# A change to a kernel

A Trainium2 kernel in Tile. Each change is traced through the code before it is run; then its result is given, and at the end why.

## The inputs

From the reference program:

~~~python
D_MODEL = 2048
BATCH = 1
SEQ = 256
DEPTH = 2
N_A_LAYERS = DEPTH // 2
N_B_LAYERS = DEPTH - N_A_LAYERS
SSD_EXPAND = 2
SSD_D_INNER = SSD_EXPAND * D_MODEL
SSD_HEAD_DIM = 64
SSD_N_HEADS = SSD_D_INNER // SSD_HEAD_DIM
SSD_N_GROUPS = 8
SSD_HEADS_PER_GROUP = SSD_N_HEADS // SSD_N_GROUPS
SSD_D_STATE = 128
SSD_CONV_W = 4
SSD_CHUNK = 256
SSD_BC_DIM = SSD_N_GROUPS * SSD_D_STATE
SSD_CONV_DIM = SSD_D_INNER + 2 * SSD_BC_DIM
SSD_IN_DIM = SSD_D_INNER + SSD_CONV_DIM + SSD_N_HEADS
DIL_PATTERNS = ((128, 1), (512, 4), (2048, 16))
DIL_N_GROUPS = len(DIL_PATTERNS)
DIL_HEADS = 8
DIL_HEAD_DIM = 128
DIL_Q_WIDTH = DIL_N_GROUPS * DIL_HEADS * DIL_HEAD_DIM
DIL_OUT_WIDTH = DIL_HEADS * DIL_HEAD_DIM
DIL_IN_DIM = DIL_Q_WIDTH + DIL_OUT_WIDTH
DIL_KV_DIM = 2 * DIL_Q_WIDTH
DIL_BLOCK = 128
DEEPNORM_ALPHA = (2 * DEPTH) ** 0.25
DEEPNORM_BETA = (8 * DEPTH) ** -0.25
LN_EPS = 1e-5
RMS_EPS = 1e-5
kernel_name = "hybrid_yoco_ssd_dilated_alibi_deepnorm"
def setup_inputs(seed: int = 0) -> dict:
    key = jax.random.key(seed)
    ks = jax.random.split(key, 20)
    f32 = jnp.float32
    nA, nB, D = N_A_LAYERS, N_B_LAYERS, D_MODEL
    nrm = lambda k, shp, sc: jax.random.normal(k, shp, f32) * sc
    dt0 = jnp.exp(jax.random.uniform(ks[8], (nA, SSD_N_HEADS), f32,
                                     np.log(1e-3), np.log(1e-1)))
    return {
        "x": nrm(ks[0], (BATCH, SEQ, D), 1.0),
        "c": nrm(ks[1], (BATCH, D), 1.0),
        "ada_w": nrm(ks[2], (DEPTH, D, 3 * D), 0.1 * D ** -0.5),
        "ada_b": nrm(ks[3], (DEPTH, 3 * D), 0.01),
        "ln_g": 1.0 + nrm(ks[4], (DEPTH, D), 0.01),
        "ln_b": nrm(ks[5], (DEPTH, D), 0.01),
        "a_in_w": nrm(ks[6], (nA, D, SSD_IN_DIM), D ** -0.5),
        "a_conv_w": nrm(ks[7], (nA, SSD_CONV_W, SSD_CONV_DIM), SSD_CONV_W ** -0.5),
        "a_conv_b": nrm(ks[9], (nA, SSD_CONV_DIM), 0.01),
        "a_dt_bias": dt0 + jnp.log(-jnp.expm1(-dt0)),
        "a_A_log": jnp.log(jax.random.uniform(ks[10], (nA, SSD_N_HEADS), f32, 1.0, 16.0)),
        "a_D": 1.0 + nrm(ks[11], (nA, SSD_N_HEADS), 0.01),
        "a_norm_g": 1.0 + nrm(ks[12], (nA, SSD_D_INNER), 0.01),
        "a_out_w": nrm(ks[13], (nA, SSD_D_INNER, D), DEEPNORM_BETA * SSD_D_INNER ** -0.5),
        "kv_w": nrm(ks[14], (D, DIL_KV_DIM), D ** -0.5),
        "b_in_w": nrm(ks[15], (nB, D, DIL_IN_DIM), D ** -0.5),
        "b_out_w": nrm(ks[16], (nB, DIL_OUT_WIDTH, D), DEEPNORM_BETA * DIL_OUT_WIDTH ** -0.5),
    }
def setup_inputs(seed=0):
    import zlib
    import numpy as np
    out = dict(_drawn_inputs(seed))
    spreads = {}
    factors = {'ada_b': 6.572, 'ln_g': 4.032, 'ln_b': 3.886, 'a_conv_b': 8.0, 'a_D': 8.0, 'a_norm_g': 8.0}
    for name, (base, spread) in spreads.items():
        noise = np.random.default_rng([zlib.crc32(name.encode()), seed]).standard_normal(out[name].shape)
        drawn = base * np.exp(spread * noise) if base else spread * noise
        out[name] = __import__('jax').numpy.asarray(drawn.astype(out[name].dtype))
    for name, factor in factors.items():
        out[name] = (out[name] * factor).astype(out[name].dtype)
    return out
~~~

## The kernel

This version passes the check below. Parts that the changes do not touch are left out, as marked.

~~~python
import heapq
import random
from contextlib import ExitStack
import numpy as np
import concourse.bass as bass
import concourse.tile as tile
from concourse import mybir
from concourse._compat import with_exitstack
F32 = mybir.dt.float32
F32R = mybir.dt.float32r
I32 = mybir.dt.int32
AF = mybir.ActivationFunctionType
ALU = mybir.AluOpType
AX = mybir.AxisListType
PSUM = bass.MemoryType.PSUM
DRAM = bass.MemoryType.DRAM
P = 128
L = 256
D = 2048
KT = D // P
DI = 4096
G = 8
HPG = 8
NH = 64
H = 8
NG = 3
ALPHA = 4.0 ** 0.25
EPS = 1e-5
SCALE = 128.0 ** -0.5
NEG = -1.0e30
SLOPES = [2.0 ** (-8.0 * n / 24.0) for n in range(1, 25)]
_SIZES = [("adab", 2 * 3 * 16), ("convw", 48 * 4), ("convb", 48), ("normg", 32),
# ... lines 33 to 37 left out
NPAR = _o
CI, CC, CB, CT, CM, NCONST = 0, 128, 144, 240, 368, 624
NKEY = 768
WSUB = [("bc", g) for g in (2, 4, 6)]
CD, CA, NBIAS = 0, NKEY, 2 * NKEY
PINS = []
LATE = 3
BYACT = ((0, 1), ())
class Halves:
    def __init__(self, tiles):
        self.tiles = tiles
    def __getitem__(self, i):
        return self.tiles[i[1] // 8][(i[0], i[1] % 8) + i[2:]]
HELD, NOPEN, AFTER = 4, 4, 1
@with_exitstack
def trunk(ctx, tc, xT, x, ada0, crow, par, cst, bias, lnrow, ada, wdt, win, wsub, wout, wkv, wk, wbin, wbout, out):
    nc = tc.nc
    del PINS[:]
    V, S, T = nc.vector, nc.scalar, nc.tensor
    cons = ctx.enter_context(tc.tile_pool(name="cons", bufs=1))
    wp = ctx.enter_context(tc.tile_pool(name="wp", bufs=3))
    act = ctx.enter_context(tc.tile_pool(name="act", bufs=1))
    sm = ctx.enter_context(tc.tile_pool(name="sm", bufs=2))
    dr = ctx.enter_context(tc.tile_pool(name="dr", bufs=2, space=DRAM))
    mm = ctx.enter_context(tc.tile_pool(name="mm", bufs=4, space=PSUM))
    aux = None
    def bcast(dst, src, off=0):
        nc.sync.dma_start(dst, bass.AP(tensor=src.tensor, offset=src.offset + off,
                                       ap=[[0, P], [1, dst.shape[-1]]]))
    cb_ = cons.tile([P, D], F32, name="cb_")
    NB = OFF["adab"][1]
    prm = cons.tile([P, NPAR - NB], F32, name="prm")
    cc = cons.tile([P, NCONST], F32, name="cc")
    cons.tile([P, 16], F32, name="pad")
    def pv(name):
        a, b = OFF[name]
        return prm[:, a - NB:b - NB]
# ... lines 75 to 77 left out
    ones = cons.tile([P, P], F32, name="ones")
    V.memset(ones, 1.0)
    def parts(width, n):
        return [slice(width // n * i, width // n * i + width // n) for i in range(n)]
    noted = {}
    def note(what, m):
        noted.setdefault(what, []).append(m.ins.name)
    def load_piece(src, n=1):
        raw = wp.tile([P, 1024], F32, name="raw", bufs=6)
        for c_ in parts(1024, n):
            m = nc.sync.dma_start(raw[:, c_], src[:, c_])
            note("half" if n > 1 else "piece", m)
        return raw
    def split(raw, into=None, n=1):
        hi, lo = into or [wp.tile([P, 1024], F32R, name=n_, bufs=4) for n_ in ("whi", "wlo")]
        for c_ in parts(1024, n):
            a = S.activation(hi[:, c_], raw[:, c_], AF.Copy)
            m = V.tensor_tensor(lo[:, c_], raw[:, c_], hi[:, c_].bitcast(F32), op=ALU.subtract)
            if n > 1:
                note("low", m)
                note("high", a)
        return hi.rearrange("p (k n) -> p k n", k=2), lo.rearrange("p (k n) -> p k n", k=2)
    def stir(to, n, after=None):
        for i in range(n):
            m = T.matmul(to, ones, ones, start=True, stop=True)
            if after is not None and i == 0:
                PINS.append((m.ins.name, after.ins.name))
    jobs = []
    def background(n, every=1):
        state[0] += n
        while state[0] >= every and jobs:
            state[0] -= every
            jobs.pop(0)()
    state, recent = [0], [None]
    def cm_piece(src, q, ps, ahi, alo, k0=0, k1=KT, raw=None, n=1):
        hi, lo = split(load_piece(src[q]) if raw is None else raw, n=n)
        for k in range(2):
# ... lines 115 to 124 left out
    def acc_pair(pool=None):
        return [(pool or mm).tile([P, 2, L], F32, name="acc") for _ in range(2)]
    def cm_part(part, ps, w, k, kt, both, high, first):
        hi, lo = w
        for n in range(2):
            c_ = slice(n * P, n * P + P)
            if part == "hi":
                T.matmul(ps[n], hi[:, k, c_], both[:, kt], start=first, stop=False, skip_group_check=True)
            else:
                T.matmul(ps[n][:, 0, :], lo[:, k, c_], high[:, kt, :], start=first, stop=False, skip_group_check=True)
    def split4(raw):
        return [t.rearrange("p k n -> p (k n)").rearrange("p (k n) -> p k n", k=4) for t in split(raw)]
    def sides(i):
        return ("lo", "hi") if i % 2 else ("hi", "lo")
    def cm_wide(src, both, high, rate=(0, 1), k0=0):
        ps = acc_pair()
        for q in range(k0 // 4, KT // 4):
            w = split4(load_piece(src[q]))
            for part in sides(q - k0 // 4):
                for k in range(4):
                    cm_part(part, ps, w, k, 4 * q + k, both, high, part == "hi" and 4 * q + k == k0)
            background(*rate)
        return ps
    def join(ps, dst):
        for n in range(2):
            S.activation(dst[:, n, :], ps[n][:, 1, :], AF.Copy)
            V.tensor_tensor(dst[:, n, :], ps[n][:, 0, :], dst[:, n, :], op=ALU.add)
    def cm_join(src, dst, rate=(0, 1)):
        join(cm_wide(src, xp, xhi, rate), dst)
    def tiles(ps):
        return [ps[n // 2][:, n % 2, :] for n in range(4)]
    def tm_piece(src, q, ps, ahi, alo, k0=0, k1=KT, raw=None, n=1):
        tm_mults(q, split(load_piece(src[q]) if raw is None else raw, n=n), ps, ahi, alo, k0, k1, range(2))
    def tm_mults(q, w, ps, ahi, alo, k0, k1, blocks):
        hi, lo = w
        for k in range(2):
            kt = 2 * q + k
            for b in blocks:
                h_, l_ = ahi(kt)[:, b * P:b * P + P], alo(kt)[:, b * P:b * P + P]
                begin = T.matmul(ps[b], h_, hi[:, k, :], start=kt == k0, stop=False)
                T.matmul(ps[b], h_, lo[:, k, :], start=False, stop=False)
                end = T.matmul(ps[b], l_, hi[:, k, :], start=False, stop=kt == k1 - 1)
        recent[0] = begin
        return end
    def tm_pair():
        return [mm.tile([P, 512], F32, name="acc") for _ in range(2)]
    def tm_chunk(src, ahi, alo, nk=KT, rate=(0, 1), k0=0, pre=None, keep=()):
        ps = tm_pair()
        n = nk // 2 - len(keep)
# ... lines 174 to 183 left out
    def split_act(dst_hi, dst_lo, val, hi_engine=None):
        S.activation(dst_hi, val, AF.Copy)
        V.tensor_tensor(dst_lo, val, dst_hi.bitcast(F32), op=ALU.subtract)
    sm.tile([P, 84], F32, name="pad", bufs=1)
    magic = cons.tile([P, 2], I32, name="magic")
    V.memset(magic, 0x5F3759DF)
    def rsqrt(v, tag):
        y = sm.tile(list(v.shape), F32, name=tag + "y")
        sh = sm.tile(list(v.shape), I32, name=tag + "s")
        V.tensor_scalar(sh, v.bitcast(I32), 1, None, op0=ALU.logical_shift_right)
        V.tensor_tensor(y.bitcast(I32), magic[:, :v.shape[1]], sh, op=ALU.subtract)
        t = sm.tile(list(v.shape), F32, name=tag + "t")
        for _ in range(3):
            V.tensor_tensor(t, y, y, op=ALU.mult)
            V.scalar_tensor_tensor(t, t, -0.5, v, op0=ALU.mult, op1=ALU.mult)
            V.scalar_tensor_tensor(y, t, 1.5, y, op0=ALU.add, op1=ALU.mult)
        return y
    KIND = ("shift", "scale", "gate")
    mod = [cons.tile([P, KT, 3], F32, name=f"mod{i}") for i in range(2)]
    gated = [dr.tile([D], F32, name=f"gated{i}", bufs=1) for i in range(2)]
    adab = cc[:, CB:CT].rearrange("p (i k j) -> p i k j", i=2, j=3)
    def shift(i, kt):
        return mod[i][:, kt, 0:1]
    def scale(i, kt):
        return mod[i][:, kt, 1:2]
    def ada_load(pool, layer, kind, ct):
        raw = pool.tile([P, D], F32, name="araw", bufs=2)
        for c_ in ada_loads(layer, kind, ct):
            m = nc.sync.dma_start(raw[:, c_], ada[layer, KIND.index(kind), ct][:, c_])
            note((kind, ct, layer), m)
        return raw
    def ada_parts(layer, kind, ct):
        if layer or kind == "gate" or ct > 1:
            return [slice(0, D)]
        return [slice(768 * i, 768 * i + 768) for i in range(2)] if ct else [slice(0, 512), slice(512, 1024), slice(1024, 1280)]
    def ada_loads(layer, kind, ct):
        return [slice(0, 1024)] if layer == ct == 0 and kind != "gate" else ada_parts(layer, kind, ct)
# ... lines 221 to 238 left out
    def ada_sums(ct, n):
        return mod[ct][:, :2 * n + 2, 2].rearrange("p (j i) -> p j i", j=2)
    def ada_bias(layer, kts, kinds):
        m = mod[layer][:, kts, kinds]
        V.tensor_tensor(m, m, adab[:, layer, kts, kinds], op=ALU.add)
    def gate_out(layer):
        ada_bias(layer, slice(0, KT), slice(2, 3))
        pt = aux.tile([P, 512], F32, name="aux")[:KT, :P]
        T.transpose(pt, mod[layer][:, :, 2], ident)
        row = sm.tile([KT, P], F32, name="row", bufs=1)
        V.tensor_copy(row, pt)
        nc.sync.dma_start(gated[layer].rearrange("(k p) -> k p", p=P), row)
    def queue(pool, cols):
        loaded = [ada_load(pool, *cols[0])]
        def step(i):
            raw = loaded.pop(0)
            if i + 1 < len(cols):
                loaded.append(ada_load(pool, *cols[i + 1]))
            ada_dot(*cols[i], raw)
        jobs.extend(lambda i=i: step(i) for i in range(len(cols)))
    def drain():
        while jobs:
            jobs.pop(0)()
    def high_low():
        t = [act.tile([P, KT // 2, 2, L], F32R, name=f"act{i}") for i in range(2)]
        return Halves(t), Halves([x[:, :, 0, :] for x in t]), Halves([x[:, :, 1, :] for x in t])
    hp, hhi, hlo = high_low()
    with ExitStack() as cA:
        pa = cA.enter_context(tc.tile_pool(name="pa", bufs=1))
        y = [pa.tile([P, 2, 512], F32, name=f"y{g}") for g in range(G)]
        def as_cm(t):
            return t.rearrange("p b n -> p (b n)").rearrange("p (i l) -> p i l", i=4)
        dtT = pa.tile([P, 2, NH], F32, name="dtT")
        vv = pa.tile([P, 128], F32, name="vv")
        cumT = pa.tile([P, 2, NH], F32, name="cumT")
        dec = pa.tile([P, 2, NH], F32, name="dec")
        cumd = dr.tile([64, L], F32, name="cumd", bufs=1)
        with ExitStack() as cS:
            wp1 = cS.enter_context(tc.tile_pool(name="wp1", bufs=2))
            p0 = cS.enter_context(tc.tile_pool(name="p0", bufs=2))
            szt = [p0.tile([P, 2, 512], F32, name="sz") for _ in range(2)]
            begun = {("z", 0): (win[12], 6, szt[0]), ("z", 1): (win[13], 4, szt[1]),
                     ("xs", 1): (win[5], 4, y[1]), ("bc", 2): (win[1], 4, as_cm(y[2])),
                     ("z", 2): (win[14], 14, y[3]), ("bc", 4): (win[2], 12, as_cm(y[5])), ("z", 4): (win[16], 6, y[6]),
                     ("z", 3): (win[15], 12, y[4]), ("z", 6): (win[18], 10, p0.tile([P, 2, 512], F32, name="z6", bufs=1)),
                     ("z", 5): (win[17], 8, y[7])}
            bc, sz = {}, dict(enumerate(szt))
            def conv(ps, ct, dst):
                w = pv("convw")[:, 4 * ct:4 * ct + 4]
                acc = p0.tile([P, L], F32, name="cacc", bufs=3)
                S.activation(acc, ps, AF.Identity, bias=pv("convb")[:, ct:ct + 1], scale=w[:, 3:4])
                for j in (2, 1, 0):
                    o = 3 - j
                    V.scalar_tensor_tensor(acc[:, o:], ps[:, :L - o], w[:, j:j + 1], acc[:, o:],
                                           op0=ALU.mult, op1=ALU.add)
                S.activation(dst, acc, AF.Silu)
            def bc_conv(g, t):
                for i in range(2):
                    bc[g + i] = p0.tile([P, 2, L], F32, name="bcm", bufs=3)
                    conv(t[2 * i], 32 + g + i, bc[g + i][:, 0, :])
                    conv(t[2 * i + 1], 40 + g + i, bc[g + i][:, 1, :])
            def xs_conv(g, ps):
                w = p0.tile([P, 4, 512], F32, name="crow", bufs=1)
                rows = crow.offset + g * 5 * 512
                nc.sync.dma_start(w, bass.AP(tensor=crow.tensor, offset=rows, ap=[[0, P], [512, 4], [1, 512]]))
                taps = []
                for b in range(2):
                    taps.append([p0.tile([P, 512], F32, name=f"tap{j}", bufs=2) for j in range(3)])
                    for j in range(3):
                        V.tensor_tensor(taps[b][j], ps[b], w[:, j, :], op=ALU.mult)
                    V.tensor_tensor(y[g][:, b, :], ps[b], w[:, 3, :], op=ALU.mult)
                def add(dst, src):
                    nc.gpsimd.dma_start(dst, src, accum_op=ALU.add)
                for b in range(2):
                    for j in (2, 1, 0):
                        o = 3 - j
                        add(y[g][o:, b, :], taps[b][j][:P - o])
                        if b:
                            add(y[g][:o, b, :], taps[0][j][P - o:])
                    add(y[g][:, b, :], bass.AP(tensor=crow.tensor, offset=rows + 4 * 512, ap=[[0, P], [1, 512]]))
                S.activation(y[g], y[g], AF.Silu)
            def hh_(kt):
                return hhi[:, kt, :]
            def hl_(kt):
                return hlo[:, kt, :]
            def product(kind, g, pre=None):
                src, k0, part = begun.get((kind, g), (None, 0, None))
                if src is None:
                    src = win[{"bc": g // 2, "xs": 4 + g, "z": 12 + g}[kind]]
                if kind == "xs":
                    ps = tm_chunk(src, hh_, hl_, rate=R, k0=k0)
                    if part is not None:
                        for b in range(2):
# ... lines 332 to 335 left out
                if kind == "z":
                    ps = tm_chunk(src, hh_, hl_, rate=R, k0=k0, pre=pre)
                    if g not in sz:
                        sz[g] = p0.tile([P, 2, 512], F32, name="sz")
# ... lines 340 to 345 left out
                for w in range(2):
                    ps = cm_wide(wsub[2 * WSUB.index((kind, g)) + w], hp, hhi, rate=R, k0=k0)
                    for n in range(2):
                        if part is None:
                            t.append(p0.tile([P, L], F32, name="ct", bufs=4))
# ... lines 351 to 357 left out
            with ExitStack() as c0:
                pe = c0.enter_context(tc.tile_pool(name="pe", bufs=2))
                ex = c0.enter_context(tc.tile_pool(name="ex", bufs=4, space=PSUM))
# ... lines 361 to 363 left out
                def fetch():
                    i = len(raws)
                    if i < len(cols):
                        raws.append(ada_load((wp1, pe)[i // 2 % 2], *cols[i]))
                def fetch_x(kt):
                    xts[kt // 2] = pe.tile([P, 2, L], F32, name="xt")
                    for i in ((0, 1), (1, 2)) if kt == 0 else ((0, 2),):
                        note("x", nc.sync.dma_start(xts[kt // 2][:, slice(*i), :], xT[:, kt + i[0]:kt + i[1], :]))
                def h_step():
                    _, kind, kt = cols[h_step.i]
# ... lines 374 to 381 left out
                    if kind == "shift":
                        if kt > 1:
                            ada_bias(0, slice(kt, kt + 1), slice(0, 2))
                        t = pe.tile([P, L], F32, name="htmp")
# ... lines 386 to 391 left out
                        late.append(lambda: note("hlo", V.tensor_tensor(hlo[:, kt, :], t, hhi[:, kt, :].bitcast(F32),
                                                                        op=ALU.subtract)))
# ... lines 394 to 412 left out
                def fetch_piece():
                    if len(pieces) < len(order):
                        k, q, _ = order[len(pieces)]
                        pieces.append(load_piece(source[k][q], 2 if len(pieces) < 4 else 1))
# ... lines 417 to 419 left out
                rest = flat[1][:, :512].rearrange("p (j n) -> p j n", j=2)
                note("first", nc.sync.dma_start(cc[:, :CT], cst[:, :CT]))
                fetch()
                fetch()
                for i in range(2):
                    note("first", nc.sync.dma_start(flat[i], ada0[:, 1024 * i:1024 * i + 1024]))
                cs = cc[:, CC:CB]
                S.activation(cs, cs, AF.Silu)
                stir(first[1][1][:, 0, :P], 4)
                def spread(i, k0=0, k1=4):
                    pc = mm.tile([P, 512], F32, name="acc")
                    for k in range(k0, k1):
                        m = T.matmul(pc[:, k * P:k * P + P], cs[:, 4 * i + k:4 * i + k + 1].to_broadcast([P, P]), ident,
                                     start=True, stop=True)
                    c_ = slice(512 * i + P * k0, 512 * i + P * k1)
                    note("cb", S.activation(cb_[:, c_], pc[:, P * k0:P * k1], AF.Copy))
                    return m
# ... lines 437 to 439 left out
                def last_dots(ct):
                    n = len(cw[ct])
                    for k in range(n):
                        for j in range(2):
                            yield T.matmul(first[1 - ct][0][:, j, :64], cw[ct][k][:, j * P:j * P + P],
                                           cs[:, 16 - n + k:17 - n + k].to_broadcast([P, 64]),
                                           start=k == j == 0, stop=k == n - 1, skip_group_check=True)
                dots0 = list(last_dots(0))
                PINS.append((dots0[0].ins.name, m.ins.name))
                for m in (spread(2, 2, 4), spread(3)):
                    PINS.append((m.ins.name, dots0[-1].ins.name))
                fetch_x(0)
                V.tensor_scalar(adab[:, :, :, 1:3], adab[:, :, :, 1:3], 1.0, None, op0=ALU.add)
                note("first", nc.sync.dma_start(flat[2], ada0[:, 2048:]))
                dots1 = list(last_dots(1))
                fetch_piece()
# ... lines 456 to 464 left out
                def dt_product(raw):
                    raw = raw.rearrange("p (k n) -> p k n", n=NH)
                    pd = mm.tile([P, 2, L], F32, name="acc")
                    w = [wp.tile([P, 1024], F32R, name=n_, bufs=4).rearrange("p (k j n) -> p k j n", j=2, n=NH) for n_ in ("whi", "wlo")]
# ... lines 469 to 471 left out
                        V.tensor_tensor(w[i][:, :, 1, :], r, hi.bitcast(F32), op=ALU.subtract)
                    for kt in range(KT):
                        T.matmul(pd, w[kt // 8][:, kt % 8], hp[:, kt], start=kt == 0, stop=kt == KT - 1)
                    row = pe.tile([P, L + NH], F32, name="dtrow", bufs=1)
                    pairs = row[:, L:]
                    V.tensor_tensor(pairs, ident[:, :NH], ident[:, NH:], op=ALU.add)
                    S.activation(row[:, :L], pd[:, 0], AF.Identity, bias=pv("dtb"))
                    V.tensor_tensor(row[:NH, :L], pd[:NH, 1], row[:NH, :L], op=ALU.add)
                    pt = mm.tile([P, 2, L], F32, name="acc")[:, 0, :128]
                    for b in range(2):
                        T.matmul(pt[:, NH * b:NH * b + NH], row[:, b * P:b * P + P], pairs, start=True, stop=True)
                    V.tensor_copy(vv, pt)
                begin, done = {}, set()
                for i, (k, q, ends) in enumerate(order):
                    fetch_piece()
                    if i == 16:
                        note("later", nc.sync.dma_start(prm, par[:, NB:]))
                    if i == 20:
                        note("later", nc.sync.dma_start(cc[:, CT:], cst[:, CT:]))
                    if k == "dt":
                        dt_product(pieces[i])
# ... lines 493 to 500 left out
                    else:
                        cm_piece(source[k], q, pss[k], hhi, hlo, k0=k0, k1=k1, raw=pieces[i], n=2 if i < 4 else 1)
                    if ends:
                        del begin[k]
# ... lines 505 to 513 left out
                    while late and h_step.i % 4 == 0:
                        late.pop()()
                f, half, low, dots = noted["first"], noted["half"], noted["low"], noted[("dot", 1)]
                loads = f[:1] + noted[("scale", 0, 0)] + f[1:2] + noted[("shift", 0, 0)] + f[2:3] + noted["x"][:1] + half[:6:2] + noted["x"][1:2] + f[3:] + half[6:7] + \
                    noted[("scale", 1, 0)] + noted[("shift", 1, 0)] + half[1::2] + \
                    noted["piece"][:2] + noted[("scale", 2, 0)] + noted["piece"][2:3] + noted[("shift", 2, 0)] + noted["x"][2:3] + \
                    noted["piece"][3:4] + noted[("scale", 3, 0)] + noted[("shift", 3, 0)]
                PINS.extend((b, a, 0) for a, b in zip(loads, loads[1:]))
                PINS.append((dots1[0].ins.name, noted["product"][LATE]))
                dot = noted[("dot", 0)]
                line = dot[:2] + dot[3:5] + dot[2:3] + dot[5:] + low[0:4:2] + noted["hlo"][:1] + low[4:5] + dots[:2] + low[6:7] + dots[2:] + \
                    low[1:4:2] + noted["hlo"][1:2] + low[5::2]
                PINS.extend(zip(line[1:], line))
                high, hhis = noted["high"], noted["hhi"]
                PINS.extend([(hhis[0], high[0]), (high[2], hhis[0]), (hhis[1], high[1]), (high[3], hhis[1])] +
                            [(m, hhis[0]) for m in noted["cb"][3:]])
                PINS.extend((m, noted["hlo"][4], 0) for m in noted["later"])
                bc_conv(0, tiles(first[0]))
                xs_conv(0, pss[-1])
            aux = cS.enter_context(tc.tile_pool(name="aux", bufs=2, space=PSUM, reuse_waits="tile"))
            aux2 = cS.enter_context(tc.tile_pool(name="aux2", bufs=2, space=PSUM, reuse_waits="tile"))
            px = pe = cS.enter_context(tc.tile_pool(name="px", bufs=2, reuse_waits="tile"))
            R = (1, 5)
            scratch = wp1.tile([P, D], F32, name="araw")
# ... lines 538 to 553 left out
            pc = aux.tile([P, 512], F32, name="aux")[:, :192].rearrange("p (b h) -> p b h", b=3)
# ... lines 555 to 561 left out
            pr = aux.tile([P, 512], F32, name="aux")[:64, :L]
# ... lines 563 to 566 left out
            def stage1(g):
                pcb = aux.tile([P, 512], F32, name="aux")[:, :384].rearrange("p (a n) -> p a n", a=3)
# ... lines 569 to 571 left out
                cb = px.tile([P, 3, P], F32, name="cb")
# ... lines 573 to 575 left out
                for w in range(2):
                    h0 = g * HPG + 4 * w
                    seg = px.tile([P, 4, 2, P], F32, name="seg")
# ... lines 579 to 590 left out
                xd = px.tile([P, 2, 512], F32, name="xd", bufs=1)
                xo = px.tile([P, 512], F32, name="xo", bufs=1)
# ... lines 593 to 603 left out
            def stage2(g, segs, xd, cb, xo):
                ss = sm.tile([P, 2], F32, name="ss")
                po = aux.tile([P, 512], F32, name="aux")
# ... lines 607 to 610 left out
                for b in range(2):
                    py = aux2.tile([P, 512], F32, name="py")
# ... lines 613 to 618 left out
                ms = sm.tile([P, 2], F32, name="ms")
                V.tensor_scalar(ms, ss, 1.0 / 512, EPS, op0=ALU.mult, op1=ALU.add)
                return rsqrt(ms, "a")
            def stage3(g, rs):
                for b in range(2):
                    S.activation(y[g][:, b, :], y[g][:, b, :], AF.Copy, scale=rs[:, b:b + 1])
# ... lines 625 to 640 left out
            def last_scores(q):
                if q == 2:
                    stage3(G - 2, rs)
                    st1.extend(stage1(G - 1))
# ... lines 645 to 647 left out
        aux = ctx.enter_context(tc.tile_pool(name="auxb", bufs=2, space=PSUM, reuse_waits="tile"))
        pn = cA.enter_context(tc.tile_pool(name="pn", bufs=1, reuse_waits="tile"))
        yhi = [act.tile([P, KT, L], F32R, name=f"act{i}") for i in range(2)]
        ylo = {g: pn.tile([P, 4, L], F32R, name=f"ylo{g}") for g in (0, 1, 2, 3, 4, 7, 5, 6)}
        def mod4(t):
            return t.rearrange("p (r j) -> p r j", r=4)
        def y_tiles(g):
            for j in range(0, 4, 2):
                pt = aux.tile([P, 512], F32, name="aux").rearrange("p (i l) -> p i l", i=2)
                for i in range(2):
                    for b in range(2):
                        T.transpose(pt[:, i, b * P:b * P + P], y[g][:, b, (j + i) * P:(j + i) * P + P], ident)
                for i in range(2):
                    ct = 4 * g + j + i
                    w, hi = pv("normg")[:, ct:ct + 1], mod4(yhi[g // 4][:, ct % 16, :])
                    t = pt[:, i, :].rearrange("p (j r) -> p r j", r=4)
                    S.activation(hi, t, AF.Copy, scale=w)
                    V.scalar_tensor_tensor(mod4(ylo[g][:, j + i, :]), t, w, hi.bitcast(F32), op0=ALU.mult, op1=ALU.subtract)
        def y_ahead(q):
            if q == 0:
                y_tiles(0)
            if q % 2 == 0 and q // 2 + 1 < G:
                y_tiles(q // 2 + 1)
        pu = ctx.enter_context(tc.tile_pool(name="pu", bufs=1, side="right"))
        u = [pu.tile([P, D], F32, name=f"u{b}") for b in range(2)]
        st = [sm.tile([P, 4, 6], F32, name=f"st{b}", bufs=1) for b in range(2)]
        def residual(c, ps, b, gate_, xres, stats):
            V.tensor_tensor(gate_[1], ps, gate_[0], op=ALU.mult)
            V.scalar_tensor_tensor(u[b][:, c], xres, ALPHA, gate_[1], op0=ALU.mult, op1=ALU.add)
            for i, d in enumerate(stats):
                w = (c.stop - c.start) // len(stats)
                V.bn_stats(d, u[b][:, c.start + w * i:c.start + w * i + w])
        newton = [None]
        root = sm.tile([P, 1], F32, name="root", bufs=1)
        def root_ahead(n, b):
            S.activation(root, st[b][:, n, 0:1], AF.Sqrt, scale=0.0)
        def ln_scale(blocks=(0, 1), stats=None, shift_too=True):
            n, tag = len(blocks), "m%d%d" % (blocks[0], blocks[-1])
            mv = sm.tile([P, n, 2], F32, name=tag + "mv", bufs=1)
            for i, b in enumerate(blocks):
                V.bn_aggr(mv[:, i, :], stats or st[b])
            hv, sd, t, r, nb = (sm.tile([P, n], F32, name=tag + x, bufs=1) for x in ("hv", "sd", "t", "r", "nb"))
# ... lines 690 to 704 left out
        for n in range(4):
            ps = tm_chunk(wout[n], lambda kt: yhi[kt // 16][:, kt % 16, :], lambda kt: ylo[kt // 4][:, kt % 4, :],
                          nk=2 * KT, rate=(1, 3) if n else (0, 1), pre=None if n else y_ahead,
                          keep=[[pa.tile([P, 1024], F32R, name=f"y{2 * i + j}") for j in range(2)] for i in range(HELD)] if n == 3 else ())
            if n == 0:
                queue(pn, cols1[:16])
            gt = pn.tile([P, 512], F32, name="gt")
            bcast(gt, gated[0], 512 * n)
            c = slice(512 * n, 512 * n + 512)
            for b in range(2):
                xr = pn.tile([P, 512], F32, name="xr", bufs=2)
# ... lines 716 to 723 left out
        def normal(b, c0_, c1_, by_act):
            r, nb = norm[b]
            c = slice(c0_, c1_)
            if by_act:
                m = S.activation(u[b][:, c], u[b][:, c], AF.Identity, bias=nb, scale=r)
                if c0_ >= P * NOPEN:
                    PINS.append((m.ins.name, noted["x", AFTER, 0][0]))
            else:
                V.tensor_scalar(u[b][:, c], u[b][:, c], r, nb, op0=ALU.mult, op1=ALU.add)
        def x_tiles(kt, pool, name, blocks=(0, 1)):
            pt = aux.tile([P, 512], F32, name="aux")[:, :P * len(blocks)]
# ... lines 735 to 738 left out
            t = pool.tile([P, L], F32, name=name, bufs=2)[:, :P * len(blocks)]
# ... lines 740 to 747 left out
        def open_tiles(b, pool, name):
            norm[b] = ln_scale((b,))
            for kt in range(NOPEN):
                if kt % 2 == 0:
                    normal(b, P * kt, P * kt + L, b == 0)
                x_tiles(kt, pool, name, (b,))
        open_tiles(0, pn, "xr")
    pb = ctx.enter_context(tc.tile_pool(name="pb", bufs=1, reuse_waits="tile"))
    hx, lx = (lambda kt: xhi[:, kt, :]), (lambda kt: xlo[:, kt, :])
    kk = [pb.tile([P, 12, L], F32, name=f"kk{i}").rearrange("p (g i) l -> p g i l", g=NG) for i in range(2)]
    vt = [pb.tile([P, NG, 2, 512], F32, name=f"vt{i}") for i in range(2)]
    with ExitStack() as cL:
        pl = cL.enter_context(tc.tile_pool(name="pl", bufs=3, reuse_waits="tile"))
        R = (2, 5)
        blocks = [(wk[6 * hq + 2 * g + w], kk[hq][:, g, 2 * w:2 * w + 2, :])
                  for hq in range(2) for g in range(NG) for w in range(2)]
        values = [(wkv[2 * g + hq], vt[hq][:, g]) for hq in range(2) for g in range(NG)]
        def values_out(ps, dst):
            for b in range(2):
                S.activation(dst[:, b, :], ps[b], AF.Copy)
        def open_block(b):
            if b:
                open_tiles(b, pl, "xtmp")
            for ps in pss:
                ps.append(mm.tile([P, 512], F32, name="acc"))
# ... lines 773 to 795 left out
        for ps, (_, dst) in zip(pss, values):
# ... lines 797 to 799 left out
        for src, dst in blocks:
            cm_join(src, dst, rate=R)
        for src, dst in values[2:]:
# ... lines 803 to 805 left out
        for kt in range(KT):
            t = pl.tile([P, L], F32, name="htmp")
# ... lines 808 to 810 left out
        for n in range(4):
            cs_ = slice(512 * n, 512 * n + 512)
            lnr = [pl.tile([P, 512], F32, name=f"lnr{i}", bufs=2) for i in range(2)]
# ... lines 814 to 819 left out
    pc2 = cQ.enter_context(tc.tile_pool(name="pc2", bufs=2))
    aux2 = ctx.enter_context(tc.tile_pool(name="aux3", bufs=2, space=PSUM))
# ... lines 822 to 824 left out
    R = (0, 1)
    def queries(hq):
        qq = pc2.tile([P, 12, L], F32, name="qq").rearrange("p (g i) l -> p g i l", g=NG)
        for g in range(NG):
            for w in range(2):
                cm_join(wbin[2 * (2 * g + hq) + w], qq[:, g, 2 * w:2 * w + 2, :])
        return qq
    def attend(hq, qq):
        for i in range(4):
            h = 4 * hq + i
            bi = pc2.tile([P, NKEY], F32, name="bi", bufs=2)
# ... lines 836 to 838 left out
            pT = pc2.tile([P, 2, 4, P], F32, name="pT", bufs=1)
            for b in range(2):
                cb = slice(b * P, b * P + P)
                pq = aux.tile([P, 512], F32, name="aux")
# ... lines 843 to 845 left out
                sc = pc2.tile([P, 512], F32, name=f"sc{b}", bufs=1)
                V.scalar_tensor_tensor(sc.rearrange("p (a k) -> p a k", a=2), pq.rearrange("p (a k) -> p a k", a=2), SCALE,
                                       bi[:, 0:b + 2:b + 1], op0=ALU.mult, op1=ALU.add)
                nm = sm.tile([P, 1], F32, name="nm")
                V.tensor_reduce(nm, sc, axis=AX.X, op=ALU.max, negate=True)
                den = sm.tile([P, 1], F32, name="den")
# ... lines 852 to 854 left out
                pp = aux2.tile([P, 512], F32, name="po")
# ... lines 856 to 861 left out
            po = aux2.tile([P, 512], F32, name="po")[:, :L]
# ... lines 863 to 869 left out
    def z_gate(hq, qq):
        for w in range(2):
            z = qq[:, 1, 2 * w:2 * w + 2, :]
            cm_join(wbin[2 * (6 + hq) + w], z)
            S.activation(z, z, AF.Silu)
        V.tensor_tensor(qq[:, 0], qq[:, 0], qq[:, 1], op=ALU.mult)
# ... lines 876 to 881 left out
    oghi = pb.tile([P, H, L], F32R, name="kk0")
    oglo = pb.tile([P, H, L], F32R, name="vt0")
# ... lines 884 to 886 left out
    gt, lnt = (act.tile([P, 2, D], F32, name=f"act{i}") for i in range(2))
# ... lines 888 to 891 left out
    pf = ctx.enter_context(tc.tile_pool(name="pf", bufs=1, reuse_waits="tile"))
    og = (lambda kt: oghi[:, kt, :]), (lambda kt: oglo[:, kt, :])
    st8 = sm.tile([P, 5, 6], F32, name="st8", bufs=1)
    def add_rest(n, ps, b):
        c = slice(512 * n, 512 * n + 512)
        residual(c, ps, b, (gt[:, 0, c], gt[:, 1, c]), u[b][:, c],
                 [(st8 if b else st[b])[:, n, :]])
# ... lines 899 to 903 left out
    spare = {"hi": pb.tile([P, 3, 1024], F32R, name="kk1"), "lo": pb.tile([P, 3, 1024], F32R, name="vt1")}
    held = []
    for i in range(8):
        into = [spare[h][:, i, :] if i < 3 else pf.tile([P, 1024], F32R, name=f"{h}{i}") for h in ("hi", "lo")] \
            if i < 7 else None
        held.append(split(load_piece(wbout[2 + i // 4][i % 4]), into=into))
    diag = pf.tile([P, 2, P], F32, name="diag")
    rows = wp.tile([P, 1024], F32, name="raw", bufs=6)[:, :512]
    V.memset(rows, 0.0)
    nc.sync.dma_start(rows[:4], lnrow[3].rearrange("(c n) -> c n", c=4))
    rhi, pick, rlo = (wp.tile([P, 1024], F32R, name=h, bufs=4)[:, :512] for h in ("whi", "whi", "wlo"))
    split_act(rhi, rlo, rows)
    pick = pick.rearrange("p (c n) -> p c n", c=4)
    S.activation(pick, ident[:, :4, None].to_broadcast([P, 4, P]), AF.Copy)
    ps = [tm_pair() for _ in range(2)]
    for n in range(2):
# ... lines 920 to 923 left out
    for c in range(4):
        cs_ = slice(512 * c, 512 * c + 512)
        V.scalar_tensor_tensor(u[0][:, cs_], u[0][:, cs_], mean, lnt[:, 0, cs_], op0=ALU.subtract, op1=ALU.mult)
        if c < 3:
            V.scalar_tensor_tensor(u[0][:, cs_], u[0][:, cs_], r0, lnt[:, 1, cs_], op0=ALU.mult, op1=ALU.add)
            nc.sync.dma_start(out[:P, cs_], u[0][:, cs_])
    for q in range(4):
        tm_mults(q, held[q], ps[0], *og, 0, H, (1,))
    add_rest(2, ps[0][1], 1)
    for i, w in enumerate((slice(0, 256), slice(256, 512))):
        c = slice(1536 + w.start, 1536 + w.stop)
        half = (mm.tile([P, 512], F32, name="acc") if i else ps[1][1])[:, :w.stop - w.start]
# ... lines 936 to 939 left out
    po = [(aux if c % 2 else aux2).tile([P, 512], F32, name="aux" if c % 2 else "po") for c in range(4)]
    chunks = [(po[c], slice(512 * c, 512 * c + 512)) for c in range(4)]
    chunks[2:3] = [(po[2][:, :256], slice(1024, 1280)),
                   (mm.tile([P, 512], F32, name="acc")[:, :256], slice(1280, 1536))]
    for po_, c in chunks[-1:] + chunks[:-1]:
        k, c = c.start // 512, slice(c.start % 512, c.start % 512 + c.stop - c.start)
        first = T.matmul(po_, pick[:, k, :], rhi[:, c], start=True, stop=False)
        PINS.append((first.ins.name, last.ins.name))
        T.matmul(po_, pick[:, k, :], rlo[:, c], start=False, stop=False)
    def by_root(b, po_, c):
        T.matmul(po_, diag[:, b], u[b][:, c], start=False, stop=True)
        S.activation(u[b][:, c], po_, AF.Copy)
        if not b or c.start < 1024:
            nc.sync.dma_start(out[b * P:b * P + P, c], u[b][:, c])
    S.activation(diag[:, 0], ident, AF.Copy, scale=r0)
    by_root(0, *chunks[4])
# ... lines 956 to 958 left out
    for c in range(4):
# ... lines 960 to 965 left out
        line.append(V.scalar_tensor_tensor(u[1][:, cs_], u[1][:, cs_], r, lnt[:, 1, cs_], op0=ALU.mult, op1=ALU.add))
        m = nc.sync.dma_start(out[P:, cs_], u[1][:, cs_])
        PINS.append((nc.sync.dma_start(out[P:, 1024:1536], u[1][:, 1024:1536]).ins.name, m.ins.name, 0))
    PINS.extend((b.ins.name, a.ins.name) for a, b in zip(line, line[1:]))
_masks = {}
def _aps(l):
    return [a for a in l if hasattr(a, "bass_ap")]
def _n(a):
    n = 1
    for _, c in list(a.ap)[1:]:
        n *= c
    return n
def price(x, e):
    outs, ins = _aps(x.outs), _aps(x.ins)
    o = outs[0]
    if e == "Pool" and "DMA" in type(x).__name__:
        return 1.0, 3.2, None, 0
    if e == "SP":
        return 0.36, 3.0 if str(o.bass_ap.tensor.space) == bass.MemoryType.DRAM and hasattr(o.bass_ap.tensor, "tag") else 0.0, None, _n(o) * list(o.ap)[0][1] * 4
    if e == "PE":
        n = _n(ins[0])
        if "float32r" in str(ins[0].dtype):
            return (n / 2400 + 0.0133 if n < 512 else 0.2268), 0.177 + n / 2400, None, 0
        if x.is_transpose:
            return 0.109, 0.273, None, 0
        if list(ins[0].ap)[0][1] == 1:
            return 1.3, 1.5, None, 0
        c = max(0.1105, n * 2 / 2400 + 0.0025)
        return 2 * c, c + 0.165 + n * 2 / 2400, None, 0
    n = max(_n(a) for a in ins + [o])
    ps = any(str(a.bass_ap.tensor.space) == bass.MemoryType.PSUM for a in ins + [o])
    ptr = sum(_n(a) == 1 for a in ins[1:]) if n > 2 else 0
    if e == "Activation":
        f = str(x.func).split(".")[1]
# ... lines 1000 to 1011 left out
class Node:
    __slots__ = ("i", "e", "occ", "lat", "tab", "nb", "pred", "succ", "allocs", "frees", "due", "at", "end", "left", "ready", "key")
def graph(ins):
    nodes, tiles, live, lastpe = [], {}, {}, {}
    for x in ins:
        if type(x).__name__ == "BassTilePoolBoundary":
            continue
# ... lines 1019 to 1022 left out
        nodes.append(v)
        for a, w in [(a, False) for a in _aps(x.ins)] + [(a, True) for a in _aps(x.outs)]:
            b = a.bass_ap
            t = b.tensor
            if not hasattr(t, "tag"):
                continue
            ap = [tuple(p) for p in b.ap]
            psum = str(t.space) == bass.MemoryType.PSUM
            w = w or psum
            if psum or str(t.space) == bass.MemoryType.DRAM:
                mask, p0, p1 = 1, 0, 1
            else:
                f = 1
                for s in list(t.shape)[1:]:
                    f *= s
                key = (f, b.offset, tuple(ap))
                if key not in _masks:
                    off = b.offset % f
                    idx = [off]
                    for s, c in ap[1:]:
                        idx = [q + s * r for q in idx for r in range(c)] if s else idx
                    m = 0
# ... lines 1045 to 1071 left out
RATE, DMALAT, LANES = 425e3, 2.0, 8
FIRST, WAVE, LATE_RATE = 3.5, 155.0, 380e3
ROUNDS = 260
COLD = 6.2
LOOK = 3
def sem(e):
    return 0.06 if e == "PE" else 0.045
def build(ins, pools):
    nodes, tiles = graph(ins)
    ordinal, bytag = {}, {}
# ... lines 1082 to 1115 left out
    return nodes, tiles, bytag, ordinal, rng
def prepare(ins, pools, pins=()):
    nodes, tiles, bytag, ordinal, rng = build(ins, pools)
    n = len(nodes)
# ... lines 1120 to 1125 left out
        a, b, bufs, full, part = rng[tag]
# ... lines 1127 to 1150 left out
def forward(P, key, hold, penalty=1.3):
    nodes, tiles, bytag, ordinal, rng = P
    n = len(nodes)
    left = [len(v.pred) for v in nodes]
# ... lines 1155 to 1175 left out
    def release(i):
        v = nodes[i]
        if v.allocs:
            for t in v.allocs:
                waiting[tiles[t][0]][ordinal[t]] = i
            for t in v.allocs:
                pump(tiles[t][0])
        else:
            go(i)
    def pump(tag):
        w, s = waiting[tag], slots[tag]
        while s and nexta[tag] in w:
            i = w.pop(nexta[tag])
            at, old = heapq.heappop(s)
            if old != -1:
                slotedge.append((old, bytag[tag][nexta[tag]]))
            nexta[tag] += 1
            ready[i] = max(ready[i], at + sem(nodes[i].e) if old != -1 else 0.0)
            aleft[i] -= 1
            if aleft[i] == 0:
                go(i)
    def go(i):
        v = nodes[i]
        if v.e is None:
            begin(i, ready[i])
        else:
            heapq.heappush(fut[v.e], (ready[i], key[i], i))
# ... lines 1203 to 1362 left out
    def edge(j, i):
        a, b = nodes[j], nodes[i]
        if a.e is None:
            g = 0.0
        elif not b.pred.get(j, 1):
            g = 0.0 if a.e != b.e else occ[j]
        elif a.e == b.e and a.e != "SP":
            g = lat[j] + 0.034 if b.pred.get(j) == 2 and a.e != "PE" else occ[j]
        else:
            g = lat[j] + (sem(b.e) if b.e else 0.0)
        rsucc[i].append((j, g + occ[i] - occ[j]))
        cnt[j] += 1
# ... lines 1375 to 1393 left out
    def go(i):
        v = nodes[i]
        if v.e is None:
            begin(i, ready[i])
        else:
            heapq.heappush(fut[v.e], (ready[i], -start[i], i))
    def begin(i, t):
        r[i] = t
        e = nodes[i].e
        if e:
            free[e] = t + occ[i]
        for j, g in rsucc[i]:
            ready[j] = max(ready[j], t + g)
            cnt[j] -= 1
            if cnt[j] == 0:
                go(j)
# ... lines 1410 to 1434 left out
def arrange(tc, rounds=ROUNDS):
    ins = list(tc.nc.cur_bb.bb.instructions)
    work = [x for x in ins if type(x).__name__ != "BassTilePoolBoundary"]
    P = prepare(ins, tc.info.pools, PINS)
# ... lines 1439 to 1449 left out
    for i in best[1]:
        e = P[0][i].e
        if e in last:
            tc.add_manual_dep(work[i], last[e].name, mybir.DependencyInfo(
                mybir.DependencyClass.NoSync, mybir.DependencyReason.DATA), reason="order")
        last[e] = work[i]
def _cm(v):
    return v.reshape(-1, P).T
def _pieces(w, ncol=512, k=2):
    K_, N_ = w.shape
    a = w.reshape(K_ // (P * k), k, P, N_ // ncol, ncol)
    return np.ascontiguousarray(a.transpose(3, 0, 2, 1, 4)).reshape(N_ // ncol, K_ // (P * k), P, k * ncol)
def _dt(w):
    return w.reshape(1, KT, P, NH).transpose(0, 2, 1, 3).reshape(1, P, KT * NH)
# ... lines 1464 to 1467 left out
    def put(name, a):
        par[:a.shape[0], OFF[name][0]:OFF[name][1]] = a
# ... lines 1470 to 1511 left out
def kernel(**inputs):
# ... lines 1513 to 1519 left out
    for name, a in laid.items():
        a = np.ascontiguousarray(a)
        arrays[f"in_{name}"] = a
        args[name] = nc.dram_tensor(f"in_{name}", a.shape, _mybir.dt.from_np(a.dtype), kind="ExternalInput").ap()
    out = nc.dram_tensor("out", (L, D), _mybir.dt.float32, kind="ExternalOutput").ap()
# ... lines 1525 to 1530 left out
~~~

## The check

Each version is built for the chip and then run in the instruction-level simulator with its race detector on. The run must end, and the outputs must be finite and agree with the reference within bounds. A version can fail by a data race, a semaphore race, a deadlock, NaN or inf, wrong values, a read of memory that it has not written, or a refusal by the build. The simulator fills memory that was never written with NaN and refuses most reads of bytes that still belong to an earlier tile. Tile gives a tile its slot at its first write; tiles of one tag take their slots in the order in which the code first writes them, while other ready work may be reordered; a deadlock over slots is found when the kernel is built.

## Change 1, to the kernel above

~~~diff
--- before.py
+++ after.py
@@ -285,7 +285,7 @@
             bc, sz = {}, dict(enumerate(szt))
             def conv(ps, ct, dst):
                 w = pv("convw")[:, 4 * ct:4 * ct + 4]
-                acc = p0.tile([P, L], F32, name="cacc", bufs=3)
+                acc = p0.tile([P, L], F32, name="cacc", bufs=2)
                 S.activation(acc, ps, AF.Identity, bias=pv("convb")[:, ct:ct + 1], scale=w[:, 3:4])
                 for j in (2, 1, 0):
                     o = 3 - j
@@ -298,9 +298,11 @@
                     conv(t[2 * i], 32 + g + i, bc[g + i][:, 0, :])
                     conv(t[2 * i + 1], 40 + g + i, bc[g + i][:, 1, :])
             def xs_conv(g, ps):
-                w = p0.tile([P, 4, 512], F32, name="crow", bufs=1)
-                rows = crow.offset + g * 5 * 512
-                nc.sync.dma_start(w, bass.AP(tensor=crow.tensor, offset=rows, ap=[[0, P], [512, 4], [1, 512]]))
+                w = p0.tile([P, 5, 512], F32, name="crow", bufs=1)
+                m = nc.sync.dma_start(w, bass.AP(tensor=crow.tensor, offset=crow.offset + g * 5 * 512,
+                                                 ap=[[0, P], [512, 5], [1, 512]]))
+                if g == 0:
+                    PINS.append((m.ins.name, noted["hlo"][11], 0))
                 taps = []
                 for b in range(2):
                     taps.append([p0.tile([P, 512], F32, name=f"tap{j}", bufs=2) for j in range(3)])
@@ -309,13 +311,16 @@
                     V.tensor_tensor(y[g][:, b, :], ps[b], w[:, 3, :], op=ALU.mult)
                 def add(dst, src):
                     nc.gpsimd.dma_start(dst, src, accum_op=ALU.add)
-                for b in range(2):
-                    for j in (2, 1, 0):
-                        o = 3 - j
-                        add(y[g][o:, b, :], taps[b][j][:P - o])
+                V.tensor_tensor(y[g], y[g], w[:, 4:5, :].to_broadcast([P, 2, 512]), op=ALU.add)
+                def moved(dst, src, o):
+                    for b in range(2):
+                        add(dst(b)[o:], src(b)[:P - o])
                         if b:
-                            add(y[g][:o, b, :], taps[0][j][P - o:])
-                    add(y[g][:, b, :], bass.AP(tensor=crow.tensor, offset=rows + 4 * 512, ap=[[0, P], [1, 512]]))
+                            add(dst(1)[:o], src(0)[P - o:])
+                tap = [lambda b, j=j: taps[b][j] for j in range(3)]
+                moved(tap[1], tap[0], 1)
+                moved(lambda b: y[g][:, b, :], tap[2], 1)
+                moved(lambda b: y[g][:, b, :], tap[1], 2)
                 S.activation(y[g], y[g], AF.Silu)
             def hh_(kt):
                 return hhi[:, kt, :]
@@ -472,7 +477,7 @@
                         V.tensor_tensor(w[i][:, :, 1, :], r, hi.bitcast(F32), op=ALU.subtract)
                     for kt in range(KT):
                         T.matmul(pd, w[kt // 8][:, kt % 8], hp[:, kt], start=kt == 0, stop=kt == KT - 1)
-                    row = pe.tile([P, L + NH], F32, name="dtrow", bufs=1)
+                    row = p0.tile([P, 512], F32, name="tap0", bufs=2)[:, :L + NH]
                     pairs = row[:, L:]
                     V.tensor_tensor(pairs, ident[:, :NH], ident[:, NH:], op=ALU.add)
                     S.activation(row[:, :L], pd[:, 0], AF.Identity, bias=pv("dtb"))
@@ -979,7 +984,7 @@
     outs, ins = _aps(x.outs), _aps(x.ins)
     o = outs[0]
     if e == "Pool" and "DMA" in type(x).__name__:
-        return 1.0, 3.2, None, 0
+        return 0.6, 8.0, None, 0
     if e == "SP":
         return 0.36, 3.0 if str(o.bass_ap.tensor.space) == bass.MemoryType.DRAM and hasattr(o.bass_ap.tensor, "tag") else 0.0, None, _n(o) * list(o.ap)[0][1] * 4
     if e == "PE":
~~~

### Trace

1. The diff in order.
 - `conv`: tag `cacc` in `p0` goes from 3 to 2 slots of 1024 B.
 - `xs_conv` load: tag `crow` grows from [P,4,512] to [P,5,512] (8192 to 10240 B). One DMA brings five rows, and for g == 0 a pin on `noted["hlo"][11]` is added.
 - `xs_conv` sums: the bias row is added by a VectorE `tensor_tensor` instead of two accumulating DMAs. Tap 0 is accumulated into tap 1, then taps 2 and 1 into `y[g]`.
 - `dt_product`: `row` leaves `pe` tag `dtrow` and becomes a [:, :320] slice of a `tap0` tile in `p0`.
 - `price`: the cost of a Pool DMA goes from (1.0, 3.2) to (0.6, 8.0).
 - No PSUM tag and no hand-written semaphore changes.

2. `cacc`. Could two slots block? Each `conv` call writes `acc` with one `S.activation`, updates it three times on VectorE and ends with the Silu into `dst`. No call keeps `acc` after that. With calls a, b, c, call c takes the slot of whichever of a and b ends its Silu first, and neither Silu needs anything from c. Two slots suffice for progress, and even one would.

3. `crow`. The old code read the bias at `rows + 4 * 512`, so each group has five rows of 512 and the stride between groups is `5 * 512`. The new pattern `[[0, P], [512, 5], [1, 512]]` from `g * 5 * 512` covers elements 0 to 2559 of group g. For g = 0 this ends just where group 1 starts; for g = 7 it ends at 20480, the end of eight groups, the extent that the old bias read also reached. `w[:, j]` for j = 0..3 keeps its meaning, and `w[:, 4:5]` is the bias written by the same DMA. The name `rows` is not used again inside `xs_conv`; the later `rows` in `trunk` is a separate assignment.

4. The pin. Does index 11 exist? `late.append(lambda: note("hlo", ...))` makes one entry per kt, for 16 kt, and `late.pop()()` runs them before and inside the order loop. `xs_conv(0, pss[-1])` is called after that loop. Part of `h_step` and of the loop is left out, but `hlo` for all 16 kt must be written for the products, and the flush stands in the loop, so twelve entries are there. Could it close a cycle? The crow load is traced after every `hlo` operation and no `hlo` operation reads crow or anything made from it. The form `(name, name, 0)` is already used for loads against `noted["hlo"][4]`. `arrange` and `prepare` are partly left out; nothing printed gives this pin a path back.

5. The algebra. The old sum was y[t] = w3·x[t] + tap2[t−1] + tap1[t−2] + tap0[t−3] + bias. New: `moved(tap[1], tap[0], 1)` gives tap1'[t] = tap1[t] + tap0[t−1]. Then y gets tap2[t−1], and `moved(..., tap[1], 2)` adds tap1'[t−2] = tap1[t−2] + tap0[t−3]. The shifts agree.

6. The seam between blocks. In `moved` with o = 1: b = 0 adds src(0)[:127] into dst(0)[1:]; b = 1 adds src(1)[:127] into dst(1)[1:] and src(0)[127:] into dst(1)[:1]. With o = 2: src(0)[126:] goes into dst(1)[:2]. For t = 128 (block 1, row 0), tap1'[126] is needed, which is row 126 of block 0 and already holds tap0[125]. For t = 130, tap1'[128] has tap0[127] from the one-row DMA. At the very start, rows 0 and 1 of block 0 get nothing, which is the zero padding. The binding `lambda b, j=j: taps[b][j]` fixes j, and `taps` is full when called.

7. Are the accumulates ordered? The Trainium skill's DMA page warns that an accumulate reads its destination and writes later, and that queue order does not protect it; the earlier semaphore must be awaited. Here every dependency is visible in access patterns: `tap1[b][1:]` is written by the first set and read by the last, and `y[g]` rows are touched by the VectorE add, then by tap 2, then by tap 1. Tile tracks RAW, WAR and WAW on these tiles and emits the waits. The former code relied on the same tracking for successive adds into one `y[g]` block; the new RAW from a DMA-accumulated tap to a DMA source is of the same kind. The two pieces of dst(1) are disjoint in partitions. Within one DMA each destination is named once.

8. The VectorE add. `y[g]` is [P,2,512], the broadcast is [P,1,512] to [P,2,512] with step 0 in a free dimension. Both inputs lie in SBUF from partition 0, so the quadrants agree. Output and first input are the same elements at the same places. It follows the two multiplies by `w[:, 3, :]` that write both halves, so all bytes are written. The final Silu reads y after all accumulates.

9. `row` in `tap0`. First writes: `row` comes first (its `pairs` add), then taps[0][0] and taps[1][0] of group 0. Two slots: row in one, taps[0][0] in the other, and taps[1][0] must wait until one of them is released. Row's readers are the two pairs of `T.matmul(pt[...], row[...], pairs)` ending in `vv`, which do not need taps. Is anything unwritten? `pairs` covers columns 256–319 and the activation columns 0–255 on all 128 partitions; `pd` is written by matmuls on all partitions, as the stationary slice is 2×64 wide. The 320-column view leaves columns 320–511 unread. For group 1, taps[0][0] waits for tap0's DMA reads of group 0, which end early in `moved`. No cycle arises.

10. Space. `p0` gains 2048 − 1024 = 1024 B; the `pe` of `c0` loses 1280 B. While `c0` is open the sum falls by 256 B. Afterwards `px` replaces `pe`. Printed `pe` tags were araw 16384, xt 4096, htmp 2048, dtrow 1280, together 23808 B; printed `px` tags are cb 3072, seg 8192, xd 4096, xo 2048, together 17408 B. The later phase is thus 6400 B lower by printed tags, more than the 1024 B added. Hidden lines of `stage1` may hold more tiles, so an exact total cannot be formed; this leaves a small doubt.

11. `price`. The tuple steers only the order computed by `arrange`. Dependencies and slot order still hold in `forward`, which pumps slots in tag order, so an altered order remains consistent.

12. Weighing. No certain fault was found. The riskiest new access is the DMA read of `taps[b][1]` after its own DMA accumulation; it is closed by Tile's tracking of the tap tiles in `add(dst(b)[o:], src(b)[:P - o])`. Space after `c0` is the residual doubt. The forecast is a pass.

Verdict before the run: it passes the check (chance of passing: 86 in 100).

### Result

The version passed the check. It also gave the right result on a Trainium2 chip.

## Why change 1 passed

A near version was refused by the build:

~~~text
ValueError: Not enough space for pool "pe" with 23.25 kb per partition, max_allocated=0 in MemoryType.SB. There was 21.71875 kb per partition left
  Pool allocated at kernel.py:364
  line 1531, in kernel: trunk(tc, out=out, **args)
~~~

From that version to this one:

~~~diff
--- before.py
+++ after.py
@@ -286,5 +286,5 @@
             def conv(ps, ct, dst):
                 w = pv("convw")[:, 4 * ct:4 * ct + 4]
-                acc = p0.tile([P, L], F32, name="cacc", bufs=3)
+                acc = p0.tile([P, L], F32, name="cacc", bufs=2)
                 S.activation(acc, ps, AF.Identity, bias=pv("convb")[:, ct:ct + 1], scale=w[:, 3:4])
                 for j in (2, 1, 0):
@@ -478,5 +478,5 @@
                     for kt in range(KT):
                         T.matmul(pd, w[kt // 8][:, kt % 8], hp[:, kt], start=kt == 0, stop=kt == KT - 1)
-                    row = pe.tile([P, L + NH], F32, name="dtrow", bufs=1)
+                    row = p0.tile([P, 512], F32, name="tap0", bufs=2)[:, :L + NH]
                     pairs = row[:, L:]
                     V.tensor_tensor(pairs, ident[:, :NH], ident[:, NH:], op=ALU.add)
~~~

The tightest place is SBUF space while `pe` is open beside `p0`. The rule, that a pool must fit in the bytes left per partition, comes from the message.

The five-row `w = p0.tile([P, 5, 512], F32, name="crow", bufs=1)` costs 2048 B more than four rows. The near version has `cacc` with three slots and `dtrow` in `pe`. The message asks 23.25 kb for `pe`, which is `araw` 16384 + `xt` 4096 + `htmp` 2048 + `dtrow` 1280 = 23808 B, with 21.71875 kb left: 1568 B short.

Two lines close this. `name="cacc", bufs=2` frees 1024 B, so 22.71875 kb is left. `row = p0.tile([P, 512], F32, name="tap0", bufs=2)[:, :L + NH]` reuses an existing tag, so `pe` needs 22 kb, and 736 B remain. By these sums either line alone still fails: `cacc` alone by 544 B, `row` alone by 288 B (not run).

Neither line blocks slots. Each `conv` releases `acc` after its Silu, and the readers of `row` need nothing from the taps, so the `tap0` tile that takes its slot next can wait for it.

The accumulate order is kept by Tile's tracked dependencies, as the Trainium skill requires of an accumulating DMA beside other accesses of its bytes.

The trace in hindsight. Step 10 met the deciding place: its 256 B fall while `c0` is open is right, and its printed `pe` sum of 23808 B equals the message's 23.25 kb. It did not show that this was the tight spot, and its doubt over an exact total is settled by the passing build.

Step 9 is false in "the two pairs of `T.matmul(pt[...], row[...], pairs)`": the loop `for b in range(2)` makes two matmuls in all. It also leaves out a reader: `V.tensor_tensor(row[:NH, :L], pd[:NH, 1], row[:NH, :L], op=ALU.add)` reads `row` too, and it needs no tap either. Its conclusion stands.

Step 6's "rows 0 and 1 of block 0 get nothing" holds only for the add with o = 2. With o = 1 only row 0 gets nothing, and row 1 of `y[g]` gets row 0 of tap 2, as the sum of step 5 asks.

Steps 4, 10 and 11 rest partly on left-out lines: the `hlo` count, hidden `stage1` tiles and the scheduler.

To carry over. When a tile in a long-lived pool grows, sum the pools open at the same time for each phase, and check that the slots or tags given up elsewhere repay the growth before the next pool is opened. For each tag made smaller or shared, trace that its earlier holder is released without needing the later one.
